# A change to a kernel

A Trainium2 kernel in raw Bass. Each change is traced through the code before it is run; then its result is given, and at the end why.

## The inputs

From the reference program:

~~~python
D_MODEL = 1024
BATCH = 1
SEQ = 256
DEPTH = 1
FOX_HEADS = 8
FOX_HEAD_DIM = 128
FOX_WIDTH = FOX_HEADS * FOX_HEAD_DIM
FOX_BLOCK = 128
GDN_HEADS = 8
GDN_HEAD_K = 128
GDN_HEAD_V = 128
GDN_K_WIDTH = GDN_HEADS * GDN_HEAD_K
GDN_V_WIDTH = GDN_HEADS * GDN_HEAD_V
GDN_CONV = 4
GDN_CONV_CH = 2 * GDN_K_WIDTH + GDN_V_WIDTH
GDN_CHUNK = 64
D_FF = 2816
FFN_CONV = 3
EPS = 1e-6
IN_SIZES = (FOX_WIDTH, FOX_WIDTH, FOX_WIDTH, FOX_HEADS,
            GDN_K_WIDTH, GDN_K_WIDTH, GDN_V_WIDTH, GDN_HEADS, GDN_HEADS, GDN_V_WIDTH,
            D_MODEL, D_MODEL)
D_IN = sum(IN_SIZES)
GRID_W = 64
NA_WIDTH = D_MODEL // 2
NA_HEADS = 8
NA_HEAD_DIM = NA_WIDTH // NA_HEADS
WIN_ROWS_MAX = 8
WIN_COLS = 16
POOL_WIDTH = D_MODEL - NA_WIDTH
POOL_WINDOWS = (2, 4, 8, 16)
POOL_GROUPS = len(POOL_WINDOWS)
POOL_GROUP_DIM = POOL_WIDTH // POOL_GROUPS
MIX_WIDTH = NA_WIDTH + POOL_WIDTH
IN_WIDTH = 3 * NA_WIDTH + POOL_WIDTH
D_FF_2 = -(-8 * D_MODEL // (3 * 256)) * 256
def setup_inputs(seed=0):
    out = dict(first_inputs(seed))
    for name, value in second_inputs(seed + 1).items():
        if name != "x":
            out[name + "_2"] = value
    return out
def setup_inputs(seed=0):
    import zlib
    import numpy as np
    out = dict(_drawn_inputs(seed))
    spreads = {}
    factors = {'gdn_norm': 2.929,
     'norm1_g_2': 4.546,
     'q_norm_g_2': 8.0,
     'k_norm_g_2': 8.0,
     'rpb_2': 19.992,
     'pool_scale_2': 5.232,
     'norm2_g_2': 12.524}
    for name, (base, spread) in spreads.items():
        noise = np.random.default_rng([zlib.crc32(name.encode()), seed]).standard_normal(out[name].shape)
        drawn = base * np.exp(spread * noise) if base else spread * noise
        out[name] = __import__('jax').numpy.asarray(drawn.astype(out[name].dtype))
    for name, factor in factors.items():
        out[name] = (out[name] * factor).astype(out[name].dtype)
    return out
~~~

## The kernel

This version passes the check below. Parts that the changes do not touch are left out, as marked.

~~~python
from contextlib import ExitStack
import numpy as np
import concourse.bass as bass
from concourse import mybir
F32 = mybir.dt.float32
F32R = mybir.dt.float32r
ALU = mybir.AluOpType
ACT = mybir.ActivationFunctionType
AX = mybir.AxisListType
P = 128
T = 256
TT = T // P
# ... lines 13 to 17 left out
FF = 2816
KF = FF // P
PW = 256
WIDE = 2 * PW
HALF = 4
# ... lines 23 to 25 left out
GRID = 64
GRID_ROWS = T // GRID
WIN_COLS = 16
# ... lines 29 to 40 left out
PARAMS = {}
# ... lines 42 to 48 left out
CONSTS = {}
# ... lines 50 to 54 left out
N_CONSTS = _at
GK, GQ, GV = 1, 0, 2
CONV_ORDER = [("k", 2), ("z", 0), ("k", 3), ("q", 0), ("z", 0), ("q", 1), ("q", 2), ("z", 1),
# ... lines 58 to 63 stand in the diff
        out.append((product, x, "fm" if fm else "tm", w, k0, kt, c0, PW))
    def add_wide(product, x, w, k0, kt, c0, apart=PW):
        out.append((product, x, "wide", w, k0, kt, c0, apart))
    for k in (0, HALF):
        for j in range(2):
            add(("k", j), "mix", True, "w_in", k, HALF, C_GK + j * PW)
    for i, (kind, j) in enumerate(CONV_ORDER):
# ... lines 71 to 97 left out
    for kind, j, c in (("qk2", 0, 0), ("qk2", 1, 1), ("u2", 0, 6), ("v2", 0, 4)):
        for k in (0, HALF):
            add_wide((kind, j), "norm1", "w_in_2", k, HALF, c * PW, 2 * PW if kind == "qk2" else PW)
    for k in (4, 0):
        for c in range(2):
            add_wide(("out2", c), "pooled" if k else "na", "w_out_2", k, HALF, c * WIDE)
    for k in (0, HALF):
        for s, w in enumerate(("w_gate_2", "w_up_2")):
            out.append((("up2", s, 0), "norm2", "hl", w, k, HALF, 0, PW))
# ... lines 107 to 126 stand in the diff
COPY_AT = {p: END[p[:2]] for p in SEQ} | {("k", 0): 4, ("k", 1): 5}
CONV_AT = {COPY_AT[p]: c for c, p in enumerate(CONVS)}
Z_AT = {COPY_AT[p]: p[1] for p in SEQ if p[0] == "z"}
CONV_BOTH = [c for c, p in enumerate(CONVS) if p not in (("k", 0), ("k", 1))]
SQUARED = [c for c, p in enumerate(CONVS) if p[0] != "v"]
# ... lines 132 to 134 left out
for _j in range(KF // 2):
    for _s in range(2):
        UP_AT.setdefault(END["up", _s, _j] if _j else END["up", 1, 0], []).append((_s, _j))
TAP_AT = {(END["up", s, j] + 2 if j else END["up", 1, 0] + 2 + s): (s, j) for s in range(2) for j in range(KF // 2)}
# ... lines 139 to 144 stand in the diff
        UP2_AT.setdefault(END["up2", _s, _j], []).append((_s, _j))
TAIL2_AT = {(END["up2", 1, j] + 1): j for j in range(KF // 2)}
RPB_AT = [END["up", 1, j] for j in (3, 4, 5, 6)]
MASK_AT = [END["up", 1, KF // 2 - 1] + 4 + i for i in range(HEADS)]
# ... lines 149 to 156 left out
def build(nc, a, out, scratch_a, scratch_x, scratch_c):
    ctx = ExitStack()
    with ctx:
        def sem(name):
            return ctx.enter_context(nc.semaphore(name))
        BASE, UNIT = 16512, 8192
        def at(name, shape, unit, dt=F32, skip=0):
            return nc.alloc_sbuf_tensor_at(name, shape, dt, offset=BASE + int(unit * UNIT) + skip)[:]
# ... lines 165 to 168 left out
        whi = [at(f"panel_hi{i}", [P, HALF * PW], 6 + i / 2, F32R) for i in range(4)]
        wlo = [at(f"panel_lo{i}", [P, HALF * PW], 8 + i / 2, F32R) for i in range(4)]
# ... lines 171 to 205 left out
        acth = at("act_hi", [P, KF, T], 11, F32R)
        actl = at("act_lo", [P, KF, T], 13.75, F32R)
# ... lines 208 to 211 left out
        f2_tanh = [at(f"f2_tanh{i}", [P, 2, T], 17, skip=2048 * i) for i in range(4)]
# ... lines 213 to 217 left out
        band = at("band", [P, 4, TT, T], 22)
        wpool = at("wpool", [P, 4, P], 23)
# ... lines 220 to 225 stand in the diff
        small_at = [BASE + 25 * UNIT]
        def small(name, shape, dt=F32, bytes_=4):
# ... lines 228 to 251 left out
        def C(name):
            lo, hi = CONSTS[name]
            return cst[:, lo:hi]
        def PR(name):
            lo, hi = PARAMS[name]
# ... lines 257 to 261 left out
        rsq, half_rsq = st[:, 120:124], st[:, 124:126]
# ... lines 263 to 281 left out
        def wide(i):
            return slice(i * WIDE, (i + 1) * WIDE)
# ... lines 284 to 318 left out
        s_x = [[sem(f"x_landed{m}_{c}") for c in range(2)] for m in range(TT)]
# ... lines 320 to 325 left out
        s_hi, s_lo, s_half = sem("half_hi_split"), sem("half_lo_split"), sem("half_multiplied")
# ... lines 327 to 361 left out
        s_rpb, s_band, s_wpool, s_gain = (sem(f"{n}_landed") for n in ("rpb", "band", "wpool", "gain_final"))
        s_rpb_masked = sem("rpb_masked")
        s_f_acc, s_f_taps, s_f_tanh, s_f_stt, s_f_mul, s_f_hi, s_f_lo = (
            sem(f"ffn_{n}") for n in ("copied", "taps", "tanh", "silu", "product", "hi", "lo"))
        s_n_sq, s_n_ss, s_n_ms, s_n_rs, s_n_tok = (sem(f"qk2_{n}") for n in ("squares", "sums", "means", "rsqrt",
                                                                            "normalised"))
        s_na_exp, s_na_rec, s_na_norm = (sem(f"na_{n}") for n in ("exp", "reciprocal", "normalised"))
# ... lines 369 to 374 stand in the diff
        rings = {"few": [0, 1], "conv": [4, 0, 1], "fox": [2, 3], "side": [4, 5, 6, 7], "gemm": [0, 1, 2, 3]}
        ring_at = dict.fromkeys(rings, 0)
        def bank_for(ring, key):
            n = rings[ring][ring_at[ring] % len(rings[ring])]
            ring_at[ring] += 1
            place[key] = (n, uses[n])
            uses[n] += 1
            return banks[n]
        def bank_of(key):
            return banks[place[key][0]]
        def room(key):
            n, use = place[key]
            return [(s_emptied[n], use)] if use else []
        def filled(key):
            return s_filled[place[key][0]], fill[key]
        def empties(key):
            return s_emptied[place[key][0]]
        def emptied(key):
            n, use = place[key]
            return s_emptied[n], use + 1
        def will_fill(key):
            n = place[key][0]
            times[n] += 1
            fill[key] = times[n]
            return s_filled[n]
        def product(key):
# ... lines 401 to 406 stand in the diff
            if key in CONVS and CONVS.index(key) in CONV_BOTH:
                return "conv"
            return "few" if END[key] <= END["gate_g", 1] else "gemm"
        def side(key):
            return bank_for("side", key)
# ... lines 412 to 415 left out
        weights = {"w_in": a["w_in"][0], "w_branch_fox": a["w_branch_fox"][0], "w_branch_gdn": a["w_branch_gdn"][0],
# ... lines 417 to 421 left out
        def panel_view(flat, how, k0, kt):
            n = WIDE if how == "wide" else PW
            return flat[:, k0 * n:(k0 + kt) * n].rearrange("p (k c) -> p k c", c=n)
        def raw_view(i, k0, kt):
            buf = raw_early[EARLY.index(i)] if i in EARLY else raw[i % 3]
            return panel_view(buf, PLAN[i][2], k0 + (HALF if i == 3 else 0), kt)
        def raw_landed(i):
# ... lines 429 to 434 stand in the diff
        X_OF = {"mix": (xhi, xlo), "ffn": (xhi, xlo), "norm1": (xhi, xlo), "norm2": (xhi, xlo), "yf": (yfh, yfl),
                "yg": (ygh, ygl), "y": (yh, yl), "act": (acth, actl), "act2": (acth, actl), "na": (mixh, mixl),
                "pooled": (mixh, mixl)}
        HALVES_OF = {"mix": x_halves, "norm2": x_halves}
        def x_ready(x, kx):
            j = kx // 2
            if x in ("mix", "ffn", "norm1", "norm2"):
                return emptied(("turn", x, j))
            if x == "yf":
                return emptied(("fox_y", 2 * j + 1))
            if x == "yg":
                return emptied(("yg", j))
            if x == "y":
                return emptied(("y_turn", j))
            if x == "act":
                return s_f_lo, j + 1
            if x == "act2":
                return s_g_lo, j + 1
            if x == "na":
                return emptied(("na_y", 2 * j + 1))
            return emptied(("pool_y", 2 * (j - 2) + 1))
        def load_key_bias(e, hh):
            e.dma_start(key_bias[:, 0:P], rows_of(0, hh, P)).then_inc(s_kb_in, 16)
            e.dma_start(key_bias[:, P:3 * P], rows_of(0, hh, T)).then_inc(s_kb_in, 16)
        def tensor_program(e):
# ... lines 460 to 467 stand in the diff
                targets = [(*key, 0), (*key, 1)] if two else [key]
                if first:
                    for target in targets:
                        bank_for(ring_of(key), target)
                xh, xl = X_OF[x]
                hi, lo = (panel_view(w[(n - 1) % 4], how, 0, kt) for w in (whi, wlo))
                for j, ks, landed in [(j, ks, landed) for ks, landed in
# ... lines 475 to 478 left out
                    js = slice(j * P, (j + 1) * P)
# ... lines 480 to 484 left out
                    for k in ks:
                        kx = kp + k0 + k
                        if x == "mix" and kx < HALF:
                            if ("1st", kx) not in waited:
                                waited.add(("1st", kx))
                                e.wait_ge(*emptied(("turn_1st", kx)))
                        elif (x, kx // 2) not in waited:
                            waited.add((x, kx // 2))
                            e.wait_ge(*x_ready(x, kx))
# ... lines 494 to 500 left out
                    if two and last and j == 0:
                        i_.then_inc(will_fill(targets[0]), 1)
                i_.then_inc(s_half, 1)
            def turn_x(x, j):
# ... lines 505 to 512 left out
                i_.then_inc(will_fill(key), 1)
            def turn_x_1st(f):
# ... lines 515 to 520 left out
                i_.then_inc(will_fill(key), 1)
            def turn_y(j):
# ... lines 523 to 531 left out
                i_.then_inc(will_fill(key), 1)
            def row_factor(x, order):
# ... lines 534 to 537 left out
                e.wait_ge(s_rms, order)
                for m in range(TT):
                    i_ = e.transpose(bank[:, m * P:(m + 1) * P], rsq[:, m:m + 1].broadcast_to([P, P]), ident)
                i_.then_inc(will_fill(key), 1)
            def conv_turn(c):
                key = ("conv_turn", c)
                b4 = units(side(key))
                src = conv_rows(c) if CONVS[c][0] == "k" else conv_tmp[SEQ.index(CONVS[c]) % 4]
# ... lines 546 to 551 left out
                i_.then_inc(will_fill(key), 1)
            def q_sums(c):
# ... lines 554 to 565 left out
                i_.then_inc(will_fill(key), 1)
# ... lines 567 to 667 left out
            def px_64(b):
                key = ("px", 2, b)
                bank = side(key)
                first, second = BLOCKS_64
# ... lines 672 to 677 left out
            def xp_64(b):
                key = ("xp", 2, b)
                bank = side(key)
                first, second = BLOCKS_64
# ... lines 682 to 828 left out
            def pool_out(g):
# ... lines 830 to 835 left out
                mm(bank[:, 0:T], wpool[:, g, :], poolT[:, g, :]).then_inc(will_fill(key), 1)
# ... lines 837 to 936 left out
        def scalar_program(e):
            def copy(o, i_, scale=1.0):
                return e.activation(o, i_, ACT.Copy, scale=scale)
            def split(n):
# ... lines 941 to 946 stand in the diff
                how = PLAN[i][2]
                copy(panel_view(whi[(n - 1) % 4], how, 0, kt), raw_view(i, k0, kt)).then_inc(s_hi, 1)
            def row_squares(sums, src, order):
                if order > 1:
                    e.wait_ge(s_sq_act, order - 1)
                e.activation(norm_junk[0][:, 0:src.shape[-1]], src[:, 0, :], ACT.Square,
                             accum_out=sums).then_inc(s_sq_act, 1)
# ... lines 954 to 972 left out
            def conv_low(c):
                p = CONVS[c]
                tmp_free(SEQ.index(p))
                for m in range(2):
                    e.wait_ge(*product_of(p, m))
# ... lines 978 to 1037 left out
            def z_tanh(j):
                for m in range(TT):
                    i_ = SEQ.index(("z", j, m))
                    tmp_free(i_)
                    e.wait_ge(*product_of(("z", j), m))
# ... lines 1043 to 1063 left out
            def px_64():
                first, second = BLOCKS_64
# ... lines 1066 to 1077 left out
            def fox_exp(hh):
                nm, sums = fox_stats(hh)
# ... lines 1080 to 1096 left out
            def gate(kind, c, dst):
                for m in range(TT):
                    e.wait_ge(*product_of((kind, c), m))
# ... lines 1100 to 1116 left out
            def ffn_hi(j):
                e.wait_ge(s_f_mul, j + 1)
                copy(acth[:, 2 * j:2 * j + 2, :], ff_tanh[j % 4]).then_inc(s_f_hi, 1)
            def by_token(kind, j):
                dst = {"qk2": qk2[:, j].rearrange("p t s c -> p t (s c)"), "u2": u2, "v2": v2}[kind]
                e.wait_ge(s_rms2, 3)
                for m in range(TT):
                    e.wait_ge(*product_of((kind, j), m))
# ... lines 1125 to 1131 left out
            def qk_turned(j, s_):
                e.wait_ge(s_gained[0], 1)
                e.wait_ge(s_gained[1], TT)
                e.wait_ge(*filled(("qk_turn", j, s_)))
                dst, gain = (k2T, "kg") if s_ else (q2T, "qg")
                copy(dst[:, 2 * j:2 * j + 2, :], pairs(bank_of(("qk_turn", j, s_))), PR(gain)) \
                    .then_inc(empties(("qk_turn", j, s_)), 1)
            def na_exp(hh):
                nm, sums = nst[:, hh, 0:2], nst[:, hh, 2:4]
# ... lines 1141 to 1157 left out
            def ffn2_low(s, j):
                if j >= 2:
                    e.wait_ge(s_g_mul, j - 1)
                for m in range(2):
                    e.wait_ge(*product_of(("up2", s, j), m))
                    copy(ff_acc[j % 2][s][:, m, :], bank_of(("up2", s, j, m))[:, T:2 * T]).then_inc(s_g_low, 1)
# ... lines 1164 to 1174 stand in the diff
            for c in range(2):
                e.wait_ge(s_x[0][c], 16)
                row_squares(x_sums[:, 0, c:c + 1], h[:, :, wide(c)], c + 1)
            e.wait_ge(s_raw_1st, 16)
            copy(panel_view(whi[0], "fm", 0, 2), raw_view(0, 0, 2)).then_inc(s_hi_1st, 1)
            e.wait_ge(*raw_landed(0))
            copy(panel_view(whi[0], "fm", 2, 2), raw_view(0, 2, 2)).then_inc(s_hi, 1)
# ... lines 1182 to 1194 left out
            for n in range(1, STEPS + 1):
# ... lines 1196 to 1362 left out
                if n - 3 in TAIL2_AT:
                    ffn2_hi(TAIL2_AT[n - 3])
                for s, j in UP2_AT.get(n, ()):
# ... lines 1366 to 1371 stand in the diff
        def vector_program(e):
            def split(n):
                if n > STEPS:
                    return
# ... lines 1376 to 1381 stand in the diff
            def row_squares(sums, src, order):
                if order > 1:
                    e.wait_ge(s_sq_dve, order - 1)
                e.tensor_tensor_reduce(norm_junk[1][:, 0:src.shape[-1]], src[:, 1, :], src[:, 1, :], 1.0, 0.0, ALU.mult,
                                       ALU.add, sums).then_inc(s_sq_dve, 1)
            def row_means(dst, sums, order, squares_done):
                e.wait_ge(s_sq_act, squares_done)
                e.wait_ge(s_sq_dve, squares_done)
                e.tensor_reduce(dst, sums, AX.X, ALU.add).then_inc(s_msum, 1)
                e.wait_ge(s_msum, order)
                e.tensor_scalar(rsq[:, 0:2], rsq[:, 0:2], 1.0 / D, EPS, ALU.mult, ALU.add).then_inc(s_mean, 1)
            def turn_x(x, j, gain, order):
                b3 = pairs(bank_of(("turn", x, j)))
                e.wait_ge(s_xhi, order)
# ... lines 1396 to 1562 left out
            def px_64():
                first, second = BLOCKS_64
# ... lines 1565 to 1568 left out
            def xp_64():
                first, second = BLOCKS_64
                for b in range(2):
                    dst = XT[first, units_8(b), second]
                    e.wait_ge(*filled(("xp", 2, b)))
                    e.tensor_tensor(dst, dst, bank_of(("xp", 2, b))[first].rearrange("p (u w) -> p u w", u=8),
                                    ALU.subtract).then_inc(empties(("xp", 2, b)), 1)
# ... lines 1576 to 1582 left out
            def fox_bias(hh):
                nm, _ = fox_stats(hh)
# ... lines 1585 to 1593 left out
            def fox_normalise(hh):
                _, sums = fox_stats(hh)
                pb = fox_p[hh % 3]
                e.wait_ge(s_fox_exp, hh + 1)
                e.reciprocal(sums, sums).then_inc(s_fox_rec, 1)
# ... lines 1599 to 1602 left out
            def fox_lo(hh):
                e.wait_ge(s_yf_hi, hh + 1)
                e.tensor_tensor(yfl[:, hh, :], bank_of(("fox_y", hh))[:, 0:T], yfh[:, hh, :].bitcast(F32),
                                ALU.subtract).then_inc(empties(("fox_y", hh)), 1)
            def branch(kind, c, gates, s_gate):
                for m in range(TT):
                    d = gates[:, m, wide(c)]
                    e.wait_ge(s_gate, TT * c + m + 1)
                    e.wait_ge(*product_of((kind, c), m))
                    e.tensor_tensor(d, bank_of((kind, c, m)), d, ALU.mult).then_inc(empties((kind, c, m)), 1)
            def mix_lo(j):
                e.wait_ge(s_y_hi, j + 1)
                e.tensor_tensor(yl[:, 2 * j:2 * j + 2, :], pairs(bank_of(("y_turn", j))),
                                yh[:, 2 * j:2 * j + 2, :].bitcast(F32), ALU.subtract).then_inc(empties(("y_turn", j)), 1)
            def add_to_h(kind, c):
                for m in range(TT):
                    e.wait_ge(*product_of((kind, c), m))
                    e.tensor_tensor(h[:, m, wide(c)], bank_of((kind, c, m)), h[:, m, wide(c)], ALU.add) \
                        .then_inc(empties((kind, c, m)), 1)
            def gained():
                e.wait_ge(s_gain, 16)
                for m in range(TT):
                    e.tensor_tensor(norm_gain[1][:, m, :], h[:, m, wide(1)], gain_final[:, wide(1)], ALU.mult) \
                        .then_inc(s_gained[1], 1)
            def add_to_gained(c):
                for m in range(TT):
                    e.wait_ge(*product_of(("out2", c), m))
# ... lines 1630 to 1638 stand in the diff
                                               ALU.add).then_inc(s_last_half, 1)
                        to = h[:, 1, 3 * PW:4 * PW]
                        e.scalar_tensor_tensor(to, bank_of(("down2", 1, 1))[:, PW:2 * PW], half_rsq[:, 1:2], to, ALU.mult,
                                               ALU.add).then_inc(empties(("down2", 1, 1)), 1)
                    else:
                        e.scalar_tensor_tensor(h[:, m, wide(c)], bank_of(("down2", c, m)), half_rsq[:, m:m + 1],
                                               h[:, m, wide(c)], ALU.mult, ALU.add).then_inc(empties(("down2", c, m)), 1)
# ... lines 1646 to 1667 left out
            def ffn_lo(j):
                e.wait_ge(s_f_hi, j + 1)
                e.tensor_tensor(actl[:, 2 * j:2 * j + 2, :], ff_tanh[j % 4], acth[:, 2 * j:2 * j + 2, :].bitcast(F32),
                                ALU.subtract).then_inc(s_f_lo, 1)
# ... lines 1672 to 1697 left out
            def na_normalise(hh):
                pb, sums = na_p[hh % 4], nst[:, hh, 2:4]
                e.wait_ge(s_na_exp, hh + 1)
                e.reciprocal(sums, sums).then_inc(s_na_rec, 1)
# ... lines 1702 to 1705 left out
            def na_lo(pair):
                e.wait_ge(s_na_hi, pair + 1)
                e.tensor_tensor(mixl[:, pair, :], bank_of(("na_y", pair))[:, 0:T],
                                mixh[:, pair, :].bitcast(F32), ALU.subtract).then_inc(empties(("na_y", pair)), 1)
# ... lines 1710 to 1728 left out
            def ffn2_silu(j):
                th = f2_tanh[j % 4]
                e.wait_ge(s_g_tanh, j + 1)
                e.scalar_tensor_tensor(th, th, 1.0, ff_acc[j % 2][0], ALU.add, ALU.mult).then_inc(s_g_stt, 1)
            def ffn2_lo(j):
# ... lines 1734 to 1739 stand in the diff
                row_squares(x_sums[:, 1, c:c + 1], h[:, :, wide(c)], c + 1)
            row_means(rsq[:, 0:2], x_sums, 1, 2)
            e.wait_ge(s_hi_1st, 1)
            e.tensor_tensor(panel_view(wlo[0], "fm", 0, 2), raw_view(0, 0, 2),
                            panel_view(whi[0], "fm", 0, 2).bitcast(F32), ALU.subtract).then_inc(s_lo_1st, 1)
# ... lines 1745 to 1750 left out
            e.wait_ge(s_hi, 1)
            e.tensor_tensor(panel_view(wlo[0], "fm", 2, 2), raw_view(0, 2, 2),
                            panel_view(whi[0], "fm", 2, 2).bitcast(F32), ALU.subtract).then_inc(s_lo, 1)
# ... lines 1754 to 1770 left out
            for n in range(1, STEPS + 1):
                split(n + 3)
                if n == 13:
                    e.wait_ge(s_sm_hi, 1)
                    e.tensor_tensor(wsml, wsm, wsmh.bitcast(F32), ALU.subtract).then_inc(s_sm_lo, 1)
# ... lines 1776 to 1908 left out
                if n == 76:
                    for b in range(4):
                        hi, lo = (y_[:, 2 * b:2 * b + 2, :].rearrange("p h (t q) -> p (h t) q", t=2)
                                  for y_ in (ygh, ygl))
                        e.wait_ge(s_yg_hi, b + 1)
                        e.scalar_tensor_tensor(lo, units(bank_of(("yg", b))), PR("gdn_norm"), hi.bitcast(F32), ALU.mult,
                                               ALU.subtract).then_inc(empties(("yg", b)), 1)
# ... lines 1916 to 1925 left out
                for j in range(4):
                    if j < 2 and n == END["fv", j]:
                        for m in range(TT):
                            e.wait_ge(*product_of(("fv", j), m))
                            e.tensor_copy(vf[:, m, wide(j)], bank_of(("fv", j, m))).then_inc(empties(("fv", j, m)), 1)
# ... lines 1931 to 2008 left out
                if n - 3 in TAIL2_AT:
                    ffn2_lo(TAIL2_AT[n - 3])
                if n - 1 in TAIL2_AT:
                    ffn2_silu(TAIL2_AT[n - 1])
                for s, j in UP2_AT.get(n, ()):
                    ffn2_scaled(s, j)
# ... lines 2015 to 2023 stand in the diff
                return e.tensor_tensor(cols, cols, minus_half.broadcast_to([P, n]), ALU.pow)
            def mask_key_bias(hh):
                e.wait_ge(s_kb_in, 32 * (hh + 1))
                for s in (slice(0, P), slice(2 * P, 3 * P)):
# ... lines 2028 to 2046 left out
            def ffn2_mul(j):
                th = f2_tanh[j % 4]
                e.wait_ge(s_g_stt, j + 1)
# ... lines 2050 to 2055 stand in the diff
            power(rsq[:, 0:2], 2).then_inc(s_rms, 1)
            for n in range(1, STEPS + 1):
                if n == 27:
# ... lines 2059 to 2092 left out
                    e.wait_ge(s_n_ms, QK_AT[n - 2] + 1)
                    power(qk_sums(QK_AT[n - 2]), 16).then_inc(s_n_rs, 1)
                if n == END["out2", 1] + 1:
# ... lines 2096 to 2102 stand in the diff
                    return
                _, _, how, w, k0, kt, c0, apart = PLAN[i]
                if i > 3 and i not in EARLY:
                    e.wait_ge(s_lo, LAST_HALF[BEFORE[i]] + 1)
                dst = raw_view(i, 0, kt)
                parts = 2 if apart != PW else 1
# ... lines 2109 to 2113 left out
            for c in range(2):
                e.dma_start(h[:, 0, wide(c)], x_rows[:, 0, wide(c)]).then_inc(s_x[0][c], 16)
            e.dma_start(cst[:, 0:P], a["constants"][:, 0:P]).then_inc(s_ident, 16)
            _, _, _, w, k0, _, c0, _ = PLAN[0]
            e.dma_start(raw_view(0, 0, 2), w_rows(weights[w], k0, 2, c0, PW)).then_inc(s_raw_1st, 16)
            e.dma_start(prm, a["params"]).then_inc(s_params, 16)
            e.dma_start(raw_view(0, 2, 2), w_rows(weights[w], k0 + 2, 2, c0, PW)).then_inc(raw_landed(0)[0], 16)
            for i in (1, 2):
                fetch(i)
            for i in (3, *EARLY, 7, 8):
                fetch(i)
            for n in range(1, STEPS + 1):
# ... lines 2126 to 2131 stand in the diff
                        .then_inc(s_small_ab, 16)
                if n == 6:
                    e.dma_start(cst[:, P:], a["constants"][:, P:]).then_inc(s_consts, 16)
# ... lines 2135 to 2181 left out
            for c, m in ((0, 0), (0, 1), (1, 0)):
                e.wait_ge(*emptied(("down2", c, m)))
                e.dma_start(out_rows[:, m, wide(c)], h[:, m, wide(c)]).then_inc(s_out, 16)
            e.wait_ge(*emptied(("down2", 1, 1)))
            e.dma_start(out_rows[:, 1, 3 * PW:4 * PW], h[:, 1, 3 * PW:4 * PW]).then_inc(s_out, 16)
# ... lines 2187 to 2194 left out
def _constants():
# ... lines 2196 to 2204 left out
    first = np.clip(q_col - WIN_COLS // 2, 0, GRID - WIN_COLS)
# ... lines 2206 to 2209 left out
def _bands():
    t = np.arange(T)
    b = np.zeros((4, T, T), np.float32)
    for g, w in enumerate(POOL_WINDOWS):
        lo, hi = np.clip(t - w // 2, 0, T), np.clip(t + w // 2, 0, T)
# ... lines 2215 to 2243 left out
    feed.update(rpb_skew=np.ascontiguousarray(skew), params=params, constants=_constants(), bands=_bands())
# ... lines 2245 to 2254 left out
~~~

## The check

Each version is built for the chip and then run in the instruction-level simulator with its race detector on. The run must end, and the outputs must be finite and agree with the reference within bounds. A version can fail by a data race, a semaphore race, a deadlock, NaN or inf, wrong values, a read of memory that it has not written, or a refusal by the build. The simulator fills memory that was never written with NaN and refuses most reads of bytes that still belong to an earlier tile. The race detector takes semaphore waits and drains, with what follows from them, as order. Queue order serves between TensorE's matmuls and transposes, except in the row-tile case below; on another engine it does not order a compute instruction's write after an earlier compute instruction's read, whatever the distance. It also counts as data races, when nothing orders them, two engines on one PSUM bank and 32-partition quadrant, reads included; two matmuls from different row tiles of one tiling mode into one bank and quadrant; and two Pool instructions in which different Q7 cores both read or both write the same 16 partitions, the cores being counted from each operand's start partition. A wait on an engine's compute instruction covers its earlier compute instructions. Most reads of SBUF or PSUM bytes last written under another tensor's name are refused, padding included.

## Change 1, to the kernel above

~~~diff
--- before.py
+++ after.py
@@ -58,6 +58,15 @@
               ("q", 3), ("v", 0), ("z", 1), ("v", 1), ("v", 2), ("v", 3)]
 KINDS = {"k": GK, "q": GQ, "v": GV}
 DOWN_ORDER = [(k, c) for k in range(0, KF - 6, HALF) for c in range(2)] + [(k, c) for c in range(2) for k in (16, 20)]
+GROUPS = 3
+DOWN2_ORDER = [(12, 0), (12, 1), (16, 0), (20, 0), (16, 1), (20, 1)]
+BLOCKS = ("b11", "b12", "b21", "b22")
+BLOCK_STEPS = ("t3", "b11", "b21", "b22", "t2", "t1", "t4")
+GROUP_ORDER = [("t3", "b11", None, "b21", "b22", "t2", None, "t1", None, "t4")] * (GROUPS - 1) \
+    + [("t3", "b11", None, "b21", "b22", "t2", "t1", None, "t4", None, None)]
+BLOCK_BANK = {"b11": ("p1",), "b21": ("down2", 0, 0), "b22": ("down2", 1, 0), "t4": ("down2", 0, 1), "t1": ("p5",),
+              "t2": ("p6",), "t3": ("p7",)}
+SUM_3, SUM_1, SUM_2, SUM_4 = range(4)
 def panels():
     out = []
     def add(product, x, fm, w, k0, kt, c0):
@@ -107,20 +116,32 @@
     for j in range(1, KF // 2):
         for s, w in enumerate(("w_gate_2", "w_up_2")):
             out.append((("up2", s, j), "norm2", "hl", w, 0, KD, j * PW, PW))
-    for k, c in DOWN_ORDER:
+    for k, c in DOWN2_ORDER:
         add_wide(("down2", c), "act2", "w_down_2", k, min(HALF, KF - k), c * WIDE)
     return out
 PLAN = panels()
 HALVES = [(i, k, min(n, p[5] - k)) for i, p in enumerate(PLAN) for n in (2 if p[2] == "wide" else HALF,)
           for k in range(0, p[5], n)]
+def with_blocks(halves):
+    plain = [x for x in halves if PLAN[x[0]][0][0] != "down2"]
+    down2 = iter(halves[len(plain):])
+    return plain + [next(down2) if b is None else (None, g, b) for g, order in enumerate(GROUP_ORDER) for b in order] \
+        + list(down2)
+HALVES = with_blocks(HALVES)
+BLOCK_AT = {(g, b): n + 1 for n, (i, g, b) in enumerate(HALVES) if i is None}
 EARLY = (4, 5, 6)
 LANDED = [16 * sum(1 + (PLAN[j][7] != PW) for j in range(i % 3, i + 1, 3) if j != 3 and j not in EARLY)
           for i in range(len(PLAN))]
 BEFORE = [{7: 1, 8: 2, 9: 3}.get(i, i - 3) for i in range(len(PLAN))]
 STEPS = len(HALVES)
-END = {PLAN[i][0]: n + 1 for n, (i, _, _) in enumerate(HALVES)}
-LAST_HALF = {i: n for n, (i, _, _) in enumerate(HALVES)}
-FIRST_HALF = {p[0]: min(n for n, (i, _, _) in enumerate(HALVES) if PLAN[i][0] == p[0]) for p in PLAN}
+END = {PLAN[i][0]: n + 1 for n, (i, _, _) in enumerate(HALVES) if i is not None}
+LAST_HALF = {i: n for n, (i, _, _) in enumerate(HALVES) if i is not None}
+FIRST_HALF = {p[0]: min(n for n, (i, _, _) in enumerate(HALVES) if i is not None and PLAN[i][0] == p[0]) for p in PLAN}
+DOWN2_BANKS = [("down2", c, m) for c in range(2) for m in range(TT)] + [("p1",), ("p5",), ("p6",), ("p7",)]
+TOUCHES = {key: [n + 1 for n, (i, _, b) in enumerate(HALVES)
+                 if (BLOCK_BANK[b] == key if i is None else PLAN[i][0] == key[:2])] for key in DOWN2_BANKS}
+for _c in range(2):
+    END["down2", _c] = max(TOUCHES["down2", _c, m][-1] for m in range(TT))
 SEQ = [("k", 0), ("k", 1)] + [q for i, p in enumerate(CONV_ORDER) if p not in CONV_ORDER[i + 1:]
                               for q in ([(*p, m) for m in range(TT)] if p[0] == "z" else [p])]
 CONVS = [p for p in SEQ if p[0] != "z"]
@@ -139,6 +160,8 @@
 TAPS_END = END["up", 1, KF // 2 - 1] + 1
 TAP_AT[TAPS_END] = TAP_AT.pop(TAPS_END + 1)
 TAIL_AT = {n: j for n, (s, j) in TAP_AT.items() if s == 1}
+BLOCKS_FROM = [END["up2", 1, 4], END["up2", 1, 6], BLOCK_AT[0, "t4"] - 2]
+SUMS_FROM = [BLOCKS_FROM[0] + 6, BLOCKS_FROM[1] + 6, BLOCK_AT[1, "t3"]]
 UP2_AT = {}
 for _j in range(KF // 2):
     for _s in range(2):
@@ -220,6 +243,12 @@
         poolT = at("poolT", [P, 4, T], 23.25)
         gain_final = at("gain_final", [P, D], 19.5)
         sq2 = at("sq2", [P, TT, 2, PW], 23.5)
+        block_at = [{"b11": 22, "b12": 22.5, "b21": 23, "b22": 23.5}, {"b11": 0, "b12": 0.5, "b21": 16.5, "b22": 21.5}]
+        block_raw = [{b: at(f"block_{b}_{i}", [P, HALF * PW], block_at[i][b]) for b in BLOCKS} for i in range(2)]
+        act_sums = [at(f"act_sums{i}", [P, 4, P], 21, skip=2048 * i) for i in range(2)]
+        act_sums_hi = at("act_sums_hi", [P, 2 * GROUPS, 4, P], 18, F32R)
+        act_sums_lo = at("act_sums_lo", [P, 2 * GROUPS, 4, P], 19.5, F32R)
+        sum_u, sum_v, minus_w, p5_less_v = [at(f"block_sum{i}", [P, WIDE], 1, skip=2048 * i) for i in range(4)]
         mixh, mixl = at("mix_hi", [P, KD, T], 11, F32R), at("mix_lo", [P, KD, T], 12, F32R)
         na_p = [at(f"na_p{i}", [P, TT, T], 13, skip=2048 * i) for i in range(4)]
         na_pT = [at(f"na_pT{i}", [P, TT, T], 14, skip=2048 * i) for i in range(4)]
@@ -369,6 +398,10 @@
         s_na_hi, s_pool_hi = sem("na_hi"), sem("pooled_hi")
         s_g_tanh, s_g_stt, s_g_mul, s_g_hi, s_g_lo = (sem(f"ffn2_{n}") for n in ("tanh", "silu", "product", "hi", "lo"))
         s_g_low, s_g_row, s_half_rsq = sem("ffn2_low_copied"), sem("ffn2_gate_scaled"), sem("half_row_rms")
+        s_block = [[sem(f"block_row{r}_landed{i}") for r in range(2)] for i in range(2)]
+        s_block_add = [{b: sem(f"block_{b}_added{i}") for b in ("b11", "b12")} for i in range(2)]
+        s_sums, s_sums_hi, s_sums_lo = sem("act_sums"), sem("act_sums_hi"), sem("act_sums_lo")
+        s_u_copied, s_block_sums = sem("p1_copied"), sem("block_sums")
         s_out, s_last_half = sem("output_written"), sem("first_half_of_last_output")
         banks = [ctx.enter_context(nc.psum_tensor(f"bank{i}", [P, 512], F32))[:, :] for i in range(8)]
         place, uses, fill, times = {}, [0] * 8, {}, [0] * 8
@@ -401,6 +434,9 @@
             return s_half, END[key]
         def product_of(key, m):
             return product(key) if m else filled((*key, 0))
+        def down2_done(c, m):
+            n = TOUCHES["down2", c, m][-1]
+            return (s_half, n) if m or HALVES[n - 1][0] is None else filled(("down2", c, 0))
         def ring_of(key):
             if key[0] == "z" or key in (("fv", 0), ("fq", 0), ("fk", 0)):
                 return "fox"
@@ -429,6 +465,24 @@
             if i in EARLY:
                 return s_raw_early[EARLY.index(i)], 16
             return (s_raw_4th, 16) if i == 3 else (s_raw[i % 3], LANDED[i])
+        def block_rows(g, b):
+            r, c = int(b[1]) - 1, int(b[2]) - 1
+            w = weights["w_down_2"][g * HALF * P:(g + 1) * HALF * P, wide(c)]
+            return w.rearrange("(k r p) c -> r p k c", r=2, p=P)[r]
+        def block_view(t_):
+            return t_.rearrange("p (k c) -> p k c", c=WIDE)
+        KEPT_IN = {"b11": "b11", "b21": "b21", "b22": "b22", "t1": "b11", "t3": "b12", "t2": "b12", "t4": "b12"}
+        ADDED = {"t1": 1, "t3": 1, "t2": 2, "t4": 3}
+        ADDS = {"b11": 1, "b12": 3}
+        def block_landed(g, b):
+            return s_block[g % 2][int(b[1]) - 1], 32 * (g // 2 + 1)
+        def block_added(g, b):
+            buf = KEPT_IN[b]
+            return s_block_add[g % 2][buf], 16 * (g // 2 * ADDS[buf] + ADDED[b])
+        def block_ready(g, b):
+            return block_landed(g, b) if b in BLOCKS else block_added(g, b)
+        def block_split(g, b):
+            return s_lo, BLOCK_AT[g, b]
         def rows_of(sums, h0, n):
             src = scratch_c[sums]
             return bass.AP(tensor=src.tensor, offset=src.offset + h0 * T, ap=[[0, P], [1, n]])
@@ -460,8 +514,65 @@
             def mm(o, l, r, start=True, stop=True):
                 return e.matmul(o, l, r, start=start, stop=stop, skip_group_check=True)
             waited = set()
+            def x_ready_for(x, kx):
+                if (x, kx // 2) not in waited:
+                    waited.add((x, kx // 2))
+                    e.wait_ge(*x_ready(x, kx))
+            def down2_bank(n, key):
+                if n == TOUCHES[key][0]:
+                    for s, v in room(key):
+                        e.wait_ge(s, v)
+                return bank_of(key), n == TOUCHES[key][0], n == TOUCHES[key][-1]
+            def down2_first():
+                for key in DOWN2_BANKS:
+                    bank_for("side" if len(key) == 1 else "gemm", key)
+            def block_product(n):
+                _, g, b = HALVES[n - 1]
+                hi, lo = (panel_view(w[(n - 1) % 4], "wide", 0, 2) for w in (whi, wlo))
+                o, first, last = down2_bank(n, BLOCK_BANK[b])
+                e.wait_ge(s_lo, n)
+                for k in range(2):
+                    j = 2 * g + k
+                    if b in ("b11", "b21", "t4"):
+                        x_ready_for("act2", 2 * j)
+                        tile, tokens = {"b11": (2 * j, 0), "b21": (2 * j + 1, 0), "t4": (2 * j + 1, 1)}[b]
+                        xh, xl = (x_[:, tile, tokens * P:(tokens + 1) * P] for x_ in (acth, actl))
+                    else:
+                        if ("sums", j) not in waited:
+                            waited.add(("sums", j))
+                            e.wait_ge(s_sums_lo, j + 1)
+                        which = {"t1": SUM_1, "t2": SUM_2, "t3": SUM_3, "b22": SUM_4}[b]
+                        xh, xl = (x_[:, j, which, :] for x_ in (act_sums_hi, act_sums_lo))
+                    for m, (xx, ww) in enumerate(((xh, hi), (xl, hi), (xh, lo))):
+                        i_ = mm(o, xx, ww[:, k, :], first and k == 0 and m == 0, last and k == 1 and m == 2)
+                i_.then_inc(s_half, 1)
+            def down2_product(n):
+                i, k0, kt = HALVES[n - 1]
+                (_, c), x, how, _, kp, _, _, _ = PLAN[i]
+                hi, lo = (panel_view(w[(n - 1) % 4], how, 0, kt) for w in (whi, wlo))
+                e.wait_ge(s_lo, n)
+                for j in range(TT):
+                    o, first, last = down2_bank(n, ("down2", c, j))
+                    js = slice(j * P, (j + 1) * P)
+                    for k in range(kt):
+                        kx = kp + k0 + k
+                        x_ready_for(x, kx)
+                        for m, (xx, ww) in enumerate(((acth, hi), (actl, hi), (acth, lo))):
+                            i_ = mm(o, xx[:, kx, js], ww[:, k, :], first and k == 0 and m == 0,
+                                    last and k == kt - 1 and m == 2)
+                    if last and j == 0:
+                        i_.then_inc(will_fill(("down2", c, 0)), 1)
+                i_.then_inc(s_half, 1)
             def gemm(n):
                 i, k0, kt = HALVES[n - 1]
+                if n == END["up2", 1, KF // 2 - 1] + 1:
+                    down2_first()
+                if i is None:
+                    block_product(n)
+                    return
+                if PLAN[i][0][0] == "down2":
+                    down2_product(n)
+                    return
                 key, x, how, _, kp, _, _, _ = PLAN[i]
                 first, last = n - 1 == FIRST_HALF[key], n == END[key]
                 two = how in ("wide", "hl")
@@ -941,6 +1052,12 @@
                 if n > STEPS:
                     return
                 i, k0, kt = HALVES[n - 1]
+                if i is None:
+                    g, b = k0, kt
+                    e.wait_ge(*block_ready(g, b))
+                    e.wait_ge(s_half, n - 4)
+                    copy(whi[(n - 1) % 4], block_raw[g % 2][KEPT_IN[b]]).then_inc(s_hi, 1)
+                    return
                 e.wait_ge(*raw_landed(i))
                 if n > 4:
                     e.wait_ge(s_half, n - 4)
@@ -1164,11 +1281,15 @@
             def ffn2_tanh(j):
                 if j >= 4:
                     e.wait_ge(s_g_lo, j - 3)
+                    e.wait_ge(s_sums, 3 * min(j - 3, 2 * GROUPS))
                 e.wait_ge(s_g_row, j + 1)
                 e.activation(f2_tanh[j % 4], ff_acc[j % 2][0], ACT.Tanh, scale=0.5).then_inc(s_g_tanh, 1)
             def ffn2_hi(j):
                 e.wait_ge(s_g_mul, j + 1)
                 copy(acth[:, 2 * j:2 * j + 2, :], f2_tanh[j % 4]).then_inc(s_g_hi, 1)
+                if j < 2 * GROUPS:
+                    e.wait_ge(s_sums, 3 * j + 3)
+                    copy(act_sums_hi[:, j], act_sums[j % 2]).then_inc(s_sums_hi, 1)
             x_rows = a["x"][0].rearrange("(t p) d -> p t d", p=P)
             for c in range(2):
                 e.dma_start(h[:, 1, wide(c)], x_rows[:, 1, wide(c)]).then_inc(s_x[1][c], 16)
@@ -1366,6 +1487,9 @@
                     ffn2_low(s, j)
                 if n in TAIL2_AT:
                     ffn2_tanh(TAIL2_AT[n])
+                if n == TOUCHES["p1",][-1]:
+                    e.wait_ge(s_half, n)
+                    copy(sum_u, bank_of(("p1",))).then_inc(s_u_copied, 1)
             out_rows = out[0].rearrange("(t p) d -> p t d", p=P)
             e.wait_ge(s_last_half, 1)
             e.dma_start(out_rows[:, 1, 2 * PW:3 * PW], h[:, 1, 2 * PW:3 * PW]).then_inc(s_out, 16)
@@ -1376,6 +1500,11 @@
                 i, k0, kt = HALVES[n - 1]
                 w = (n - 1) % 4
                 e.wait_ge(s_hi, n)
+                if i is None:
+                    g, b = k0, kt
+                    e.tensor_tensor(wlo[w], block_raw[g % 2][KEPT_IN[b]], whi[w].bitcast(F32), ALU.subtract) \
+                        .then_inc(s_lo, 1)
+                    return
                 hi, lo = (panel_view(x[w], PLAN[i][2], 0, kt) for x in (whi, wlo))
                 e.tensor_tensor(lo, raw_view(i, k0, kt), hi.bitcast(F32),
                                 ALU.subtract).then_inc(s_lo, 1)
@@ -1630,9 +1759,35 @@
                     e.scalar_tensor_tensor(h[:, m, wide(c)], norm_gain[c][:, m, :], rsq[:, m:m + 1],
                                            bank_of(("out2", c, m)), ALU.mult, ALU.add) \
                         .then_inc(empties(("out2", c, m)), 1)
+            def add_to_rows(c, m, what):
+                return e.scalar_tensor_tensor(h[:, m, wide(c)], what, half_rsq[:, m:m + 1], h[:, m, wide(c)], ALU.mult,
+                                              ALU.add)
+            BLOCK_SUMS = 8
+            def block_sums(n):
+                if n == TOUCHES["p1",][-1]:
+                    e.wait_ge(s_half, n)
+                    e.wait_ge(s_half_rsq, 1)
+                    add_to_rows(0, 0, bank_of(("p1",))).then_inc(s_block_sums, 1)
+                if n == TOUCHES["p6",][-1]:
+                    e.wait_ge(s_half, n)
+                    e.wait_ge(s_u_copied, 1)
+                    e.tensor_tensor(sum_u, bank_of(("p6",)), sum_u, ALU.add).then_inc(s_block_sums, 1)
+                    e.wait_ge(s_block_sums, 2)
+                    e.tensor_tensor(sum_v, bank_of(("p7",)), sum_u, ALU.add).then_inc(s_block_sums, 1)
+                if n == TOUCHES["p5",][-1]:
+                    e.wait_ge(s_half, n)
+                    e.tensor_tensor(minus_w, bank_of(("p5",)), sum_u, ALU.subtract).then_inc(s_block_sums, 1)
+                    e.wait_ge(s_block_sums, 3)
+                    e.tensor_tensor(p5_less_v, bank_of(("p5",)), sum_v, ALU.subtract).then_inc(s_block_sums, 1)
+                if n == TOUCHES["p5",][-1] + 1:
+                    e.wait_ge(s_block_sums, 5)
+                    add_to_rows(1, 0, minus_w).then_inc(s_block_sums, 1)
+                    add_to_rows(0, 1, sum_v).then_inc(s_block_sums, 1)
+                    add_to_rows(1, 1, p5_less_v).then_inc(s_block_sums, 1)
             def add_scaled_to_h(c):
                 for m in range(TT):
-                    e.wait_ge(*product_of(("down2", c), m))
+                    e.wait_ge(*down2_done(c, m))
+                    e.wait_ge(s_block_sums, BLOCK_SUMS)
                     if (c, m) == (1, 1):
                         to = h[:, 1, 2 * PW:3 * PW]
                         e.scalar_tensor_tensor(to, bank_of(("down2", 1, 1))[:, 0:PW], half_rsq[:, 1:2], to, ALU.mult,
@@ -1734,6 +1889,10 @@
                 e.wait_ge(s_g_hi, j + 1)
                 e.tensor_tensor(actl[:, 2 * j:2 * j + 2, :], f2_tanh[j % 4], acth[:, 2 * j:2 * j + 2, :].bitcast(F32),
                                 ALU.subtract).then_inc(s_g_lo, 1)
+                if j < 2 * GROUPS:
+                    e.wait_ge(s_sums_hi, j + 1)
+                    e.tensor_tensor(act_sums_lo[:, j], act_sums[j % 2], act_sums_hi[:, j].bitcast(F32), ALU.subtract) \
+                        .then_inc(s_sums_lo, 1)
             e.memset(zeros, 0.0).then_inc(s_zeros, 1)
             for c in range(2):
                 e.wait_ge(s_x[1][c], 16)
@@ -2015,9 +2174,9 @@
                 if n == END["up2", 1, 0]:
                     e.wait_ge(s_rms, 5)
                     e.tensor_scalar(half_rsq, rsq[:, 0:2], 0.5, None, ALU.mult).then_inc(s_half_rsq, 1)
+                block_sums(n)
                 for c in range(2):
                     if n == END["down2", c]:
-                        e.wait_ge(s_half_rsq, 1)
                         add_scaled_to_h(c)
         def pool_program(e):
             def power(cols, n):
@@ -2050,6 +2209,23 @@
                 for m in range(2):
                     e.wait_ge(*emptied(("up2", 1, j, m)))
                 e.tensor_tensor(th, th, ff_acc[j % 2][1], ALU.mult).then_inc(s_g_mul, 1)
+            def act2_sums(j):
+                x_, s_ = f2_tanh[j % 4].rearrange("p k (m t) -> p (k m) t", m=2), act_sums[j % 2]
+                if j >= 2:
+                    e.wait_ge(s_sums_lo, j - 1)
+                e.wait_ge(s_g_mul, j + 1)
+                e.tensor_tensor(s_[:, SUM_3:SUM_1 + 1, :], x_[:, 0:2, :], x_[:, 1:4:2, :], ALU.subtract).then_inc(s_sums, 1)
+                e.wait_ge(s_sums, 3 * j + 1)
+                e.tensor_tensor(s_[:, SUM_2, :], s_[:, SUM_1, :], x_[:, 0, :], ALU.subtract).then_inc(s_sums, 1)
+                e.wait_ge(s_sums, 3 * j + 2)
+                e.tensor_tensor(s_[:, SUM_4, :], x_[:, 2, :], s_[:, SUM_2, :], ALU.add).then_inc(s_sums, 1)
+            def add_block(g, b, src, after, split=True):
+                buf = KEPT_IN[b]
+                e.wait_ge(*block_ready(g, after))
+                if split:
+                    e.wait_ge(*block_split(g, after))
+                e.dma_start(block_view(block_raw[g % 2][buf]), block_rows(g, src), accum_op=ALU.add) \
+                    .then_inc(s_block_add[g % 2][buf], 16)
             e.memset(minus_half, -0.5).then_inc(s_minus_half, 1)
             e.wait_ge(s_minus_half, 1)
             e.wait_ge(s_mean, 1)
@@ -2096,7 +2272,19 @@
                     e.wait_ge(s_mean, 5)
                     power(rsq[:, 0:2], 2).then_inc(s_rms, 1)
                 if n - 1 in TAIL2_AT:
-                    ffn2_mul(TAIL2_AT[n - 1])
+                    j = TAIL2_AT[n - 1]
+                    ffn2_mul(j)
+                    if j < 2 * GROUPS:
+                        act2_sums(j)
+                for g in range(GROUPS):
+                    if n == SUMS_FROM[g]:
+                        add_block(g, "t3", "b22", "b12", False)
+                    if n == BLOCK_AT[g, "t3"] - 2:
+                        add_block(g, "t2", "b11", "t3")
+                    if n == BLOCK_AT[g, "b11"] - 2:
+                        add_block(g, "t1", "b12", "b11")
+                    if n == BLOCK_AT[g, "t2"] - 2:
+                        add_block(g, "t4", "b21", "t2")
         def sync_program(e):
             def fetch(i):
                 if i >= len(PLAN):
@@ -2126,6 +2314,14 @@
                 for i in range(9, len(PLAN)):
                     if LAST_HALF[BEFORE[i]] + 1 == n + 3:
                         fetch(i)
+                for g in range(GROUPS):
+                    for at_, b in zip(range(0, 8, 2) if g < 2 else (0, 0, 0, 0), ("b12", "b11", "b21", "b22")):
+                        if n == BLOCKS_FROM[g] + at_:
+                            if g < 2:
+                                e.wait_ge(*emptied(("out2", 1, 1)))
+                            else:
+                                e.wait_ge(*block_split(g - 2, {"b11": "t1", "b12": "t4"}.get(b, b)))
+                            e.dma_start(block_view(block_raw[g % 2][b]), block_rows(g, b)).then_inc(block_landed(g, b)[0], 16)
                 if n == 3:
                     e.dma_start(wsm[:, :, 0:HEADS], w_rows(weights["w_in"], 0, KD, C_FF, HEADS)).then_inc(s_small_f, 16)
                     e.dma_start(wsm[:, :, HEADS:SMALL], w_rows(weights["w_in"], 0, KD, C_GA, 2 * HEADS)) \
~~~

### Trace

1. Hunks in order.
- Constants: `GROUPS = 3`, `DOWN2_ORDER`, `GROUP_ORDER`, `BLOCK_BANK`, sum indices SUM_3=0, SUM_1=1, SUM_2=2, SUM_4=3.
- `panels`/`with_blocks`: down2 panels cover k 12..21; 21 block steps are interleaved with down2 halves.
- `END`, `TOUCHES`, `BLOCKS_FROM`, `SUMS_FROM`.
- SBUF: `block_raw` (two sets), `act_sums`, `act_sums_hi/lo`, `sum_u..p5_less_v`.
- Semaphores `s_block`, `s_block_add`, `s_sums*`, `s_u_copied`, `s_block_sums`; helpers `down2_done`, `block_*`.
- TensorE: `block_product`, `down2_product`, eight banks.
- ScalarE: block split, sums hi, copy of bank p1.
- VectorE: block split, `block_sums`, sums lo, `s_half_rsq` wait moved.
- Pool: `act2_sums`, accumulating DMAs.
- SP: block loads.

2. Schedule. KF=22. Six panels give halves of 2 tiles: 2+2+2+1+2+1 = 10. With U = END["up2",1,10], groups of 10, 10 and 11 steps take 3+3+4 = 10 halves.
Group 0: t3 U+1, b11 U+2, b21 U+4, b22 U+5, t2 U+6, t1 U+8, t4 U+10. Group 1 is ten later. Group 2: t3 U+21, b11 22, (16,1) half 23, b21 24, b22 25, t2 26, t1 27, half 28, t4 29, halves 30 ((16,1) second is 28's predecessor question, see below) and 31.
Recount of halves: (12,0) U+3, U+7; (12,1) U+9, U+13; (16,0) U+17, U+19; (20,0) U+23; (16,1) U+28, U+30; (20,1) U+31. This replaces the labels above.
Last touches: p7 U+21, p1 U+22, p6 U+26, p5 U+27, (0,0) U+24, (0,1) U+29, (1,0) and (1,1) U+31. END down2: U+29, U+31.

3. Algebra. `x_` order is A11, A21, A12, A22 (tile, token half). `x_[:, 0:2] - x_[:, 1:4:2]` gives SUM_3 = A11−A21, SUM_1 = A21−A22. SUM_2 = A21−A22−A11, SUM_4 = A12+SUM_2.
Weights: t3 = B12+B22, t2 = t3+B11, t1 = B11+B12, t4 = t2+B21.
P1 = A11B11, u = P1+P6, v = u+P7.
C12 = A12B22 + SUM_2·B22 + P5 − u. With a=A21−A22: P6 = (a−A11)(B11+B12+B22), u = a(B11+B12+B22) − A11(B12+B22). P5 − u = −aB22 + A11B12 + A11B22. Adding (a−A11)B22 leaves A11B12 + A12B22, as needed.
C21 = v + A22·t4: v = a(B11+B12+B22) − A21(B12+B22) = A21B11 − A22(B11+B12+B22); adding A22·t4 leaves A21B11 + A22B21.
C22 block part = P5 − v = A21B12 − A21B11·0 …: P5 = A21B11+A21B12−A22B11−A22B12; minus v gives A21B12 + A22B22. C11 = P1 + A12B21. All four match.

4. Banks. Four "gemm" keys and four "side" keys take banks 0–3 and 4–7, each distinct; each waits `room(key)` at its first touch and starts only there. Bank (1,1) first touch U+9 is a plain half, start set.

5. Accumulate DMAs: is each ordered against readers of its buffer? `add_block` t2 waits `block_ready(t3)` and `s_lo` ≥ BLOCK_AT t3; the VectorE split waited `s_hi`, so both reads precede. t1 waits the b11 split, t4 the t2 split. Counts: `ADDS` b12=3, group 2 starts at 48+16; b11 at 16+16. Each add follows the full previous count. Accumulation is issued from GpSimd, the only queue that the Trainium skill's "DMA: Bandwidth & Descriptors" allows for it.

6. `s_block[i][r]` counts two loads and is waited only at 32·(g//2+1). Group 2's loads, order b12, b11, b21, b22, at n=U+8: b12 waits `s_lo` ≥ U+10 (t4 split), covering b11, b21, b22 splits of group 0 whose ScalarE halves waited 32. So increments beyond 32 follow those waits; Pool's wait for 32 precedes t3's add, hence that split.

7. Deadlock? Pool at n=BLOCK−2 waits a split VectorE issues at step BLOCK−3 (`split(n + 3)`). At Pool step U−1 it waits split U+1, which needs `s_half` U−3. Pool still owes `ffn2_mul(10)` at U+2, after waiting at step U for split U+2 (`s_half` U−2). Both lie within up2 steps. At U+4 Pool waits split U+6, needing the t2 add (already issued) and `s_half` U+2. VectorE: `ffn2_lo(10)` at U+4 follows split U+7, needing `s_half` U+3; step U+3 reads act tiles 12,13 only. Split of t1 (U+8) needs the add issued at Pool step U. Split of t4 (U+10), at VectorE step U+7, needs Pool's add at U+4. Group 1 t3: SUMS_FROM[1]=up2(1,6)+6, early. Group 2 t3 add at Pool U+11 waits SP's loads at U+8; b22 load waits split U+5. SP's fetch of panel (16,1) waits `s_lo` of (12,1)'s last half U+13, after the block loads. No cycle appears.

8. Sums ring. `act2_sums(j)` waits `s_sums_lo` j−1 before overwriting `act_sums[j%2]`. `ffn2_lo(j−2)` is at VectorE TAIL2+3; Pool's j runs at TAIL2_j+1, four steps past j−2's tail. `ffn2_tanh(j)` waits `s_sums` 3·min(j−3,6), protecting `f2_tanh`; maximum 18 is reached. The Pool reads after `ffn2_mul` wait `s_g_mul`; same-partition operands. The third op overwrites nothing read earlier.

9. PSUM bank p1 at n=U+22. ScalarE: `e.wait_ge(s_half, n)`, then `copy(sum_u, bank_of(("p1",)))`. VectorE: `e.wait_ge(s_half, n)`, `e.wait_ge(s_half_rsq, 1)`, then `add_to_rows(0, 0, bank_of(("p1",)))`. Is either ordered behind the other? VectorE waits `s_u_copied` only at U+26, after its read. ScalarE never waits `s_block_sums`. Indirect route: in VectorE's step U+22, `split(U+25)` waits `s_hi` ≥ U+25 first. That covers ScalarE's p1 copy only if ScalarE's split(U+25) comes after it. ScalarE's split(U+25) waits `s_half` U+21; the p1 copy sits at the end of ScalarE's step U+22. The ScalarE split call is left out, so its lookahead is unseen. With `split(n + 3)` at the loop top, as on VectorE, split(U+25) precedes the copy. With lookahead 2 or less, it would come in step U+23 or later, after the copy; yet the guard `s_half, n - 4` over four slots fits lookahead 3. Reverse route: ScalarE's waits before the copy (`s_half` U+22) depend on `s_lo` U+22, issued before VectorE's read. Both read all 128 partitions of one bank. The Trainium skill's "PSUM — Partial Sum Buffer" states that two readers on one bank and quadrant collide, and the check counts it. On the printed lines nothing orders them: a data race.

10. Remaining `block_sums`. `sum_u` written by VectorE after `s_u_copied`; `sum_v` waits count 2, which also covers `minus_w`'s read of `sum_u`; counts 3, 5, 8 fit. `add_scaled_to_h` waits 8. The removed `s_half_rsq` wait reappears at U+22.

11. Aliased SBUF. Block loads wait `emptied(("out2",1,1))`; `band`, `wpool`, `poolT` feed out2. `act_sums_lo` at 19.5, 12288 bytes, overlays `gain_final`, read by VectorE `gained()` before norm2. Tenants of units 0, 0.5, 1, 16.5, 18, 21, 21.5 are left out. `actl` ends at 13.75+2.75 = 16.5, so no overlap there.

12. Weighing. Algebra, counts and wait chains close. The p1 pair of reads by ScalarE and VectorE has no printed order and is flagged on any schedule. It is forecast to fail as a data race; the only escape is an unseen ScalarE split placement.

Verdict before the run: it fails with a data race (chance of passing: 25 in 100).

### Result

The version failed with a data race.

~~~text
PsumBankConflict: PSUM bank conflict (core 0): DVE READ(bank4) and the earlier Activation READ(bank4) both use PSUM bank 4, partitions 0-31, and nothing orders them: the earlier instruction is Activation instruction #702 and engine DVE is only synchronized with Activation instructions through #701.
Prior Instruction I-7375 : ACT Activation wait:S[half_multiplied]>=252 out=[dt.float32@block_sum0_147_set:[[512, 128], [1, 512]]] in=[dt.float32@bank4_set:[[512, 128], [1, 512]], 0, 1, 0] func=ActivationFunctionType.Copy  update:S[p1_copied]++1
Current Instruction I-9305 : DVE TensorScalarPtr wait:S[half_row_rms]>=1 out=[dt.float32@h_104_set:[[2048, 128], [1, 512]]] in=[dt.float32@bank4_set:[[512, 128], [1, 512]], dt.float32@stats_165_set+124:[[176, 128], [1, 1]], dt.float32@h_104_set:[[2048, 128], [1, 512]]] op0=AluOpType.mult reverse0=False op1=AluOpType.add reverse1=False apply_transpose=False is_tensor_scalar_addr=False is_scalar_tensor_tensor=True is_tensor_tensor_scan=False negate_second_output=False  update:S[block_sums]++1
~~~

## Trying a fix

Step 9 found this. Bank 4 is key ("p1",); Activation #702 is the `sum_u` copy, waiting `half_multiplied` 252, U+22. DVE's `add_to_rows(0, 0, ...)` waits `half_row_rms`, yet is synchronized only through #701. Its read must also wait for `s_u_copied`, as the later `sum_u` update already does.

~~~diff
--- before.py
+++ after.py
@@ -1768,4 +1768,5 @@
                     e.wait_ge(s_half, n)
                     e.wait_ge(s_half_rsq, 1)
+                    e.wait_ge(s_u_copied, 1)
                     add_to_rows(0, 0, bank_of(("p1",))).then_inc(s_block_sums, 1)
                 if n == TOUCHES["p6",][-1]:
~~~

The copy's increment now precedes VectorE's read of bank 4. No count or space changes. The copy needs `s_half` U+22, whose split VectorE issued earlier, so the new wait should not close a cycle; ScalarE's left-out step lines leave a little doubt. Banks p5, p6 and p7 have VectorE as their only printed reader. A fault in the last `block_sums` or output steps could still show. Chance of passing: 87 in 100.

The patched version passed the check.

The run confirms that the added `e.wait_ge(s_u_copied, 1)` closes the race and, in the simulator, deadlocks nothing; the patched version was not run on a chip. It cures the fault and keeps the whole change. The `s_u_copied` wait at the p6 step is now redundant.

## Why change 1 failed

The deciding rule is in the check and in the Trainium skill's "PSUM — Partial Sum Buffer": two engines may not use one bank and quadrant at once, even when both only read. Before the change, the printed code had VectorE alone reading the down2 results.

A chip would be harmed whenever the two reads overlap, and one `s_half` value releases both. That page reports `PSUM_COLLISION`, status 1004, and mostly wrong data for colliding readers.

The trace in hindsight. The trace's forecast was right, and step 9 decided it. Its doubt about ScalarE's left-out split call is settled: VectorE was synchronized only up to the instruction before the copy, so no split that VectorE had waited for came after the copy.

Step 3's "P5 − v = A21B12 − A21B11·0 …" is unfinished; the value, given next, is A21B12 + A22B22. Step 2's first labels, "(16,1) half 23", were false; U+23 is (20,0), corrected there. Step 8's "four steps past j−2's tail" is false: each j of up2 from 1 on takes four steps, so Pool's `act2_sums(j)` at TAIL2_j+1 runs nine steps past the tail of j−2; its conclusion, which rests on the `s_sums_lo` wait, stands.

Step 11 left open the left-out tenants of the aliased units. The patched version keeps them, the schedule and the accumulating DMAs unchanged, so the simulator accepts them.

To carry over. When a change gives one PSUM bank and quadrant two readers on different engines, check that a wait, or a chain of waits, orders one read after the other. A shared wait on the matmul's semaphore orders each after TensorE but not after each other.
